# Two-layer modulated gated feed-forward and recurrent-mixer stack with RMS norms

A Trainium2 kernel in raw Bass, and a series of changes to it. Each change is traced through the code, then its result is given.

The kernel runs two layers, each a gated feed-forward part, a mixing part and a second feed-forward part, over 512 columns that hold two streams of 256, of which one is left at the end of the last layer. SP streams weight slots through a four-row ring; ACT makes `w_hi`, DVE makes `w_lo`, and PE multiplies, with `raw_in`, `hi_ready`, `lo_ready` and `slot_done` ordering the ring. Beside this, 16 modulation vectors are built inside the up and down stages: ACT starts an accumulator, DVE adds the other pieces, the pool folds it across partitions with accumulating DMAs, DVE transposes and sums it into `ada_sums`, and ACT copies the sums into `mods`. The pool turns `mods` into norm gains, shifts and gates. All ordering between engines is by explicit semaphore counts.

## The inputs

The reference program's inputs, by name, type and shape:

~~~text
x: float32 [1, 256, 1024]
c: float32 [1, 1024]
ctx: float32 [1, 256, 1024]
c_ctx: float32 [1024]
w_ada: float32 [2, 1024, 9216]
b_ada: float32 [2, 9216]
ffn1_norm_g: float32 [2, 1024]
ffn1_w_in: float32 [2, 1024, 5632]
ffn1_w_out: float32 [2, 2816, 1024]
mix_norm_g: float32 [2, 1024]
w_in_mix: float32 [2, 1024, 2048]
lru_conv_w: float32 [2, 4, 512]
lru_conv_b: float32 [2, 512]
lru_w_r: float32 [2, 2, 8, 64, 64]
lru_b_r: float32 [2, 2, 512]
lru_w_i: float32 [2, 2, 8, 64, 64]
lru_b_i: float32 [2, 2, 512]
lru_lambda: float32 [2, 2, 512]
sgu_norm_g: float32 [2, 512]
sgu_w: float32 [2, 4, 128, 128]
sgu_b: float32 [2, 4, 128]
w_out_mix: float32 [2, 1024, 1024]
ffn2_norm_g: float32 [2, 1024]
ffn2_w_in: float32 [2, 1024, 5632]
ffn2_w_out: float32 [2, 2816, 1024]
final_norm_g: float32 [1024]
~~~

## The kernel

This version passes the check below. Parts that the changes do not touch are left out, as marked.

~~~python
from contextlib import ExitStack
import numpy as np
import concourse.bass as bass
from concourse import mybir
F32 = mybir.dt.float32
F32R = mybir.dt.float32r
ACT = mybir.ActivationFunctionType
ALU = mybir.AluOpType
AX_X = mybir.AxisListType.X
P = 128
D = 1024
KD = D // P
SEQ = 256
T = 512
DFF = 2816
KF = DFF // P
DEPTH = 2
LT = 4
NMOD = 9
EPS = 1e-6
RING = 4
SLOT = 8 * P
UP_SLOTS = 2 * KF
DOWN_SLOTS = 24
IN_SLOTS = 16
OUT_SLOTS = 8
LAYER_SLOTS = 2 * (UP_SLOTS + DOWN_SLOTS) + IN_SLOTS + OUT_SLOTS
SLOTS = DEPTH * LAYER_SLOTS
ADA_ORDER = [(0, 2), (0, 3), (0, 4), (0, 5), (0, 6), (0, 7), (0, 8), (1, 0), (1, 1), (1, 2),
             (1, 3), (1, 4), (1, 5), (1, 6), (1, 7), (1, 8)]
assert sorted(ADA_ORDER) == [(l, m) for l in range(DEPTH) for m in range(NMOD)][2:]
UP_MODS = {(0, 0): 4, (0, 1): 3, (1, 0): 3, (1, 1): 0}
DOWN_MODS = {(0, 0): 2, (0, 1): 2, (1, 0): 2, (1, 1): 0}
RING_FROM = 4
TURN_LAG = 10
TURN_BY = UP_SLOTS - 7
FOLD_AT = (1, 4)
GATE_LAG = 3
GATE_HIGH_AT = (1, 2, 5, 7)
GATE_LOW_AT = (0, 1, 5, 7)
SIDE = 3
SWEEP_LAG = 2
X_PIECES = 4
WARM_UP = 2
SUMS_DIRECT = 2
ADA_RING = 2
OUT_PIECES = (slice(0, 1), slice(1, 3), slice(3, 6))
OUT_LAST = slice(6, 8)
LAT0 = 112
Y_ORDER = [(0, 1, 2, 3, 4, 5, 6, 7), (0, 1, 2, 4, 5, 6, 7, 3)]
C_CVEC = 0
C_BADA = C_CVEC + KD * 2
C_GAIN = C_BADA + DEPTH * NMOD * KD
C_CONV = C_GAIN + (DEPTH * 3 + 1) * KD
C_BR = C_CONV + DEPTH * 5 * LT
C_BI = C_BR + DEPTH * 2 * LT
C_LAM = C_BI + DEPTH * 2 * LT
C_SGU = C_LAM + DEPTH * 2 * LT
N_PAR = C_SGU + DEPTH * LT
def schedule():
    at, slot, mod, ffn, tile = {}, 0, 0, 0, 0
    for l in range(DEPTH):
        for i, part in enumerate(("ffn0", "mix", "ffn1")):
# ... lines 64 to 70 left out
            else:
                f = int(part[3])
                at[l, "up", f] = dict(slot=slot, mod=mod, ffn=ffn, mods=UP_MODS[l, f], first=RING_FROM)
                slot += UP_SLOTS
                mod += UP_MODS[l, f]
                at[l, "down", f] = dict(slot=slot, mod=mod, ffn=ffn, tile=tile, mods=DOWN_MODS[l, f], first=0)
                slot += DOWN_SLOTS
                mod += DOWN_MODS[l, f]
                ffn += 1
# ... lines 80 to 82 left out
AT = schedule()
def build(nc, x_t, params, head_w, ada_w, weights, gate_w, sgu_w, sgu_b, out):
    with ExitStack() as ctx:
        def sb(name, shape, dt=F32, scope=ctx):
            return scope.enter_context(nc.sbuf_tensor(name, shape, dt))
        def sem(name):
            return ctx.enter_context(nc.semaphore(name))
        res = sb("res", [P, KD, T])
        with ExitStack() as down_scope:
            down_acc = [sb(f"down_acc{i}", [P, 2, D], F32, down_scope) for i in range(2)]
        with ExitStack() as end_scope:
            final = sb("final", [P, KD, SEQ], F32, end_scope)
        z_hi = sb("z_hi", [P, KD, T], F32R)
        z_lo = sb("z_lo", [P, KD, T], F32R)
        raw = sb("raw", [P, RING, SLOT])
        w_hi = sb("w_hi", [P, RING, SLOT], F32R)
        w_lo = sb("w_lo", [P, RING, SLOT], F32R)
        ada_raw = sb("ada_raw", [P, ADA_RING, D])
        bd = ada_raw.rearrange("p r (b c) -> p (r b) c", c=P)
        ada_turned = sb("ada_turned", [P, 2 * KD, 32])
        ada_sums = sb("ada_sums", [P, 2, 2 * KD])
        scr = sb("scr", [P, 3, T])
        mods = sb("mods", [P, DEPTH * NMOD * KD, 2])
        n_gain = sb("n_gain", [P, DEPTH * 3, KD, 2])
        n_shift = sb("n_shift", [P, DEPTH * 3, KD, 2])
        gates = sb("gates", [P, DEPTH * 3, KD, 2])
        par = sb("par", [P, N_PAR])
        c_cols = sb("c_cols", [P, KD, 32])
        ident = sb("ident", [P, P])
        ones = sb("ones", [P, P])
        lam_t = sb("lam_t", [P, 6, DEPTH * 2 * LT])
        half_b = sb("half_b", [P, 2, DEPTH * 2 * LT])
        tok = sb("tok", [P, 4])
# ... lines 116 to 140 left out
        def over(name):
            with ExitStack() as scope:
                return sb(name, [P, SLOT], F32R, scope)
        ahead_hi, ahead_lo = [None] * 3, [None] * 3
        ahead_hi[1] = over("w_hi_row5")
        l_s = sb("l_s", [P, 4, T])
# ... lines 147 to 161 left out
            ahead_hi[0] = sb("w_hi_row4", [P, SLOT], F32R, y_scope)
            ahead_lo[0] = sb("w_lo_row4", [P, SLOT], F32R, y_scope)
        v_n = sb("v_n", [P, 4, 512])
        with ExitStack() as gate_scope:
            bd_high = sb("bd_high", [P, 16, P], F32R, gate_scope)
        y_sgu = sb("y_sgu", [P, LT, T])
        xpad = sb("xpad", [P, 2, 2, SEQ + 3])
        xc = sb("xc", [P, LT, T])
        bd_low = sb("bd_low", [P, 16, P], F32R)
        ws = sb("ws", [P, LT, P])
        bs = sb("bs", [P, LT, P])
        inverse = scr[:, 0, SEQ:T]
        ada_rows = ada_turned.rearrange("p b r -> p (b r)")
        bank = [ctx.enter_context(nc.psum_tensor(f"bank{i}", [P, 512], F32)) for i in range(8)]
        pa, po, p_ada, p_misc = bank[0:4], bank[4:6], bank[6], bank[7]
        x_bank = pa[0:3] + po[1:2]
        def ss_bank(n, s):
            return ((po[0], pa[3]) if n == 0 else (p_misc, po[0]))[s]
        def spread_bank(n, s):
            return ((po[1], pa[3]) if n == 0 else (po[1], p_misc))[s]
        raw_in = [sem(f"raw_in{i}") for i in range(RING)]
        ada_in = [sem(f"ada_in{i}") for i in range(ADA_RING)]
        hi_ready, lo_ready, slot_done = sem("hi_ready"), sem("lo_ready"), sem("slot_done")
        acc_first, acc_done = sem("acc_first"), sem("acc_done")
        halves_folded, own_moved, quarters_folded = sem("halves_folded"), sem("own_moved"), sem("quarters_folded")
        turned, summed, mods_ready = sem("turned"), sem("summed"), sem("mods_ready")
        head_in = [sem(f"head_in{i}") for i in range(KD)]
        head_sum, head_mm, head_turned = sem("head_sum"), sem("head_mm"), sem("head_turned")
        x_in = [sem(f"x_in{i}") for i in range(X_PIECES)]
        par_in, out_done, mix_in, bd_in = sem("par_in"), sem("out_done"), sem("mix_in"), sem("bd_in")
        const_ready, cvec_ready = sem("const_ready"), sem("cvec_ready")
        prepped, pool_chain, dve_chain, act_chain = sem("prepped"), sem("pool_chain"), sem("dve_chain"), sem("act_chain")
        silu_ready, hid_ready = sem("silu_ready"), sem("hid_ready")
        hid_hi_ready, hid_lo_ready = sem("hid_hi_ready"), sem("hid_lo_ready")
        res_ready, sq_ready, sqsum_ready = sem("res_ready"), sem("sq_ready"), sem("sqsum_ready")
        lat_done, res_lat_ready, sq_lat_ready = sem("lat_done"), sem("res_lat_ready"), sem("sq_lat_ready")
        total_ready = sem("total_ready")
# ... lines 199 to 213 left out
        COLS = (slice(0, SEQ), slice(SEQ, T))
        LATENT, CONTEXT, BOTH = (COLS[0], COLS[0]), (COLS[1], COLS[1]), (slice(0, T), slice(0, T))
        ALONE = (COLS[0], slice(LAT0, LAT0 + SEQ))
        def all_of(n_streams):
            return BOTH if n_streams == 2 else ALONE
        def y_of(l):
            return (y_hi_alone, y_lo_alone, COLS[0]) if l == DEPTH - 1 else (y_hi, y_lo, slice(0, T))
        def y_count(l, k):
            return KD * l + Y_ORDER[l].index(k) + 1
        def row_cols(n, s):
            return COLS[s] if streams(dft(n)) == 2 else ALONE[1]
        HID0 = 2
        MODS0 = 1
        HID_LO0 = 1
        def dft(n):
            return SEQ if n >= 5 else T
        def gate_banks(l, u):
            return pa[2:4] if l == DEPTH - 1 and u % 2 else [p_ada, p_misc]
        def streams(width):
            return 1 if width == SEQ else 2
        def halves(n):
            return sum(streams(dft(i)) for i in range(n))
        def ring_piece(at, t):
            m, k = divmod(t - at["first"], KD)
            return (at["mod"] + m, k) if 0 <= m < at["mods"] else None
        def turn_of(at, t):
            for m in range(at["mods"]):
                if t == min(at["first"] + KD * m + TURN_LAG, TURN_BY):
                    return at["mod"] + m
            return None
        def acc_count(mod, k, st):
            return mod * 2 * (KD - 1) + (k - 1) * 2 + st + 1
        def quarter(g):
            first = (g % 2) * D + (g // 2) * 512
            return slice(first, first + 512)
        def acc_of(at, mod):
            return (down_acc if at["first"] == 0 else up_acc)[(mod - at["mod"]) % 2]
        def pieces(n):
            both = range(streams(dft(n)))
            return [(k, s) for k in range(KD) for s in both] if n == 0 else [(k, s) for s in both for k in range(KD)]
        def z_piece(n, k, s):
            return KD * halves(n) + pieces(n).index((k, s)) + 1
        def split_rows(n):
            return () if n == 0 or streams(dft(n)) == 1 else (6, 7) if n % 3 == 2 else (7,)
        def split_before(n):
            return sum(len(split_rows(i)) for i in range(n))
        def pool_sums(n):
            return sum(6 if len(split_rows(i)) < 2 else 5 for i in range(1, n + 1))
        def tail_bank(d, s, n):
            if n % 3 == 2 and d < 2:
                return (p_ada, p_misc)[d]
            if n == 3 * DEPTH - 1 and d in (4, 5):
                return pa[d - 4]
            return po[d % 2] if s == 0 or d not in split_rows(n) else pa[3] if d == KD - 1 else p_ada
        @block.sync
        def _(sp):
            def slot_dma(s, r):
                if isinstance(s, int) and s >= SLOTS:
                    return
                if not isinstance(s, int) or s >= RING:
                    sp.wait_ge(lo_ready, s - (RING - 1))
                src = weights[s] if isinstance(s, int) else weights[bass.ds(s, 1)].rearrange("a p n -> p (a n)")
                sp.dma_start(raw[:, r, :], src).then_inc(raw_in[r], 16)
            def piece_dma(at, t):
                row = ring_piece(at, t)
# ... lines 279 to 289 left out
            def stage(base):
                def body(i):
                    for q in range(4):
                        slot_dma(base + 8 + i * 4 + q, q)
                return body
# ... lines 295 to 300 left out
            for i in range(X_PIECES):
                rows = slice(i * KD // X_PIECES, (i + 1) * KD // X_PIECES)
                sp.dma_start(res[:, rows, :], x_t[:, rows, :]).then_inc(x_in[i], 16)
            sp.dma_start(par[:], params).then_inc(par_in, 16)
            for k in range(KD):
# ... lines 306 to 311 left out
            for l in range(DEPTH):
                for f in range(2):
# ... lines 314 to 322 left out
                    for t in range(DOWN_SLOTS):
                        piece_dma(down, t + ADA_RING)
                        slot_dma(down["slot"] + 8 + t, t % RING)
                        if f == 0 and t == KD * down["mods"]:
                            sp.wait_ge(acc_done, acc_count(down["mod"] + down["mods"] - 1, KD - 1, 1))
                            for a in range(2):
                                sp.dma_start(bd[64 * a:64 * a + 64, :, 64 * a:64 * a + 64], gate_w[l, a]).then_inc(bd_in, 16)
                    if f == 0:
                        sp.wait_ge(slot_done, down["slot"] + DOWN_SLOTS)
                        sp.dma_start(ws[:], sgu_w[l]).then_inc(mix_in, 16)
                        sp.dma_start(bs[:], sgu_b[l].partition_broadcast(P)).then_inc(mix_in, 16)
# ... lines 334 to 338 left out
                        for i in range(2):
                            body(IN_SLOTS // 4 + i)
            def out_dma(rows):
                sp.dma_start(out[:, rows, :], final[:, rows, :]).then_inc(out_done, 16)
            for i, rows in enumerate(OUT_PIECES):
                sp.wait_ge(final_ready, i + 1)
# ... lines 345 to 349 left out
        def _(pe):
            def product(bank, blk, r, x_hi, x_lo, k, part, start, stop, ahead=None):
                c = slice(blk * P, (blk + 1) * P)
                to, at = part
# ... lines 354 to 357 left out
                return m
            def sums(dst, src, s, start, stop):
                for j in range(2):
                    m = 2 * s + j
# ... lines 362 to 370 left out
            def throwaway(n, bank, width=P):
                for i in range(n):
                    pe.matmul(bank[:, 0:width].rearrange("p (m j) -> p m j", j=P), ident[:],
                              ident[:].unsqueeze(1).to_broadcast([P, width // P, P]), start=True, stop=True)
# ... lines 375 to 398 left out
            def norm_spread(n, s):
                pe.wait_ge(rstd_ready, halves(n) + s + 1)
                spread(spread_bank(n, s), s).then_inc(bcast_done, 1)
            def norm(n):
                norm_sums(n, 0)
                throwaway(2, pa[SIDE])
                norm_spread(n, 0)
                if n == 3 * DEPTH:
                    spread(pa[0], 0).then_inc(again_done, 1)
                if n < 3 * DEPTH:
                    throwaway(3, pa[SIDE])
# ... lines 410 to 493 left out
            def up_stage(l, f):
                at = AT[l, "up", f]
                n = 3 * l + 2 * f
                part = all_of(streams(dft(n)))
                def slot(i, p):
                    q = p % 4
                    j2 = at["ffn"] * KF + i * 2 + p // 2
                    pe.wait_ge(lo_ready, at["slot"] + i * 4 + p + 1)
                    if q % 2 == 0:
                        pe.wait_ge(hid_ready, HID0 - 1 + j2)
                    for k in range(KD):
                        m = product(pa[q], k, q, z_hi, z_lo, k, part, k == 0, k == KD - 1)
                    m.then_inc(slot_done, 1)
                pe.wait_ge(hid_ready, HID0 + at["ffn"] * KF)
                first_slots(n, at["slot"], pa[0:SIDE])
                for p in range(SIDE, 4):
                    slot(0, p)
                if at["mods"]:
                    for t in range(4, UP_SLOTS):
                        slot(t // 4, t % 4)
                else:
                    with pe.Fori(1, UP_SLOTS // 4) as i:
                        for p in range(4):
                            slot(i, p)
# ... lines 518 to 627 left out
                def block(d, k):
                    ahead = d - 4 if l == DEPTH - 1 and 4 <= d < 7 else None
                    return product(tail_bank(d, 0, n), k, d % RING, high, low, k, (cols, cols), k == order[0], k == order[-1], ahead)
# ... lines 631 to 640 left out
                def slot(d):
                    begin(d)
                    for k in order:
                        m = block(d, k)
                    m.then_inc(slot_done, 1)
# ... lines 646 to 713 left out
        def _(act):
            def split_hi(s, r):
                if isinstance(s, int) and s >= SLOTS:
                    return
                if isinstance(s, int):
                    act.wait_ge(raw_in[r], 16 * (s // RING + 1))
                act.activation(w_hi[:, r, :], raw[:, r, :], ACT.Copy).then_inc(hi_ready, 1)
            def square_free(d, n):
                if n and d >= 3 and d <= 1 + pool_sums(n) - pool_sums(n - 1):
                    act.wait_ge(sqsum_ready, pool_sums(n - 1) + d - 2)
# ... lines 724 to 730 left out
            def square_half(d, n, s):
                if s == 0:
                    act.wait_ge(sqsum_ready, pool_sums(n - 1) + d - 2)
                    act.wait_ge(res_lat_ready, split_before(n) + split_rows(n).index(d) + 1)
                else:
                    act.wait_ge(res_ready, HID0 + KD * (n - 1) + d + 1)
                act.activation(scr[:, d % 2, COLS[s]], res[:, d, COLS[s]], ACT.Square).then_inc(
                    sq_ready if s else sq_lat_ready, 1)
            def by_gain(d):
                g = C_GAIN + 3 * DEPTH * KD + d
                act.activation(res[:, d, 0:SEQ], res[:, d, 0:SEQ], ACT.Copy, scale=par[:, g:g + 1]).then_inc(gain_ready, 1)
            def root(n):
                act.wait_ge(ss_done, halves(n) + 1)
                act.activation(tok[:, 0:2], ss_bank(n, 0)[:, 0:2], ACT.Sqrt, bias=eps, scale=1.0 / D).then_inc(var_ready, 1)
            def norm(n, base):
                if n == 3 * DEPTH:
                    root(n)
                    act.wait_ge(again_done, 1)
                    act.activation(inverse, pa[0][:, 0:SEQ], ACT.Copy).then_inc(inverse_ready, 1)
                    return
                def z_high(k, s):
                    act.wait_ge(zt_ready, z_piece(n, k, s))
                    act.activation(z_hi[:, k, row_cols(n, s)], scr[:, k % 3, COLS[s]], ACT.Identity,
                                   bias=n_shift[:, n, k, s:s + 1]).then_inc(z_hi_ready, 1)
                if not split_rows(n):
                    for k, s in pieces(n):
                        z_high(k, s)
                        if n == 3 * DEPTH - 1 and k == 4:
                            split_hi(base + 3, 3)
                        if n == 0 and s == 1:
                            for q in {0: (1,), 1: (2,), 6: (3,)}.get(k, ()):
                                split_hi(q, q)
                        if n == 0 and s == 1 and k == 4:
                            act.wait_ge(lam_ready, 1)
                            act.activation(lam_t[:, 1, :], lam_t[:, 0, :], ACT.Exp, scale=-1.0).then_inc(lam_ready, 1)
                    act.activation(warm[:], ones[:, 0:1], ACT.Silu)
                    return
                def weight(q):
                    act.wait_ge(slot_done, base - 3 + q)
                    split_hi(base + q, q)
                for d in split_rows(n):
                    square_half(d, n, 0)
                if split_rows(n)[0] == 7:
                    weight(1)
                    z_high(0, 0)
                    z_high(1, 0)
                    weight(2)
                    z_high(2, 0)
                    z_high(3, 0)
                    square_half(7, n, 1)
                else:
                    weight(2)
                    square_half(6, n, 1)
                    for k in range(4):
                        z_high(k, 0)
                    square_half(7, n, 1)
                for k in range(4, KD):
                    z_high(k, 0)
                weight(3)
                for k in range(KD):
                    z_high(k, 1)
            def ring_acts(at, t):
                row = ring_piece(at, t)
                if row is not None and row[1] == 0:
                    mod = row[0]
                    act.wait_ge(ada_in[0], 16 * (mod * KD // ADA_RING + 1))
                    if mod >= 2:
                        act.wait_ge(summed, mod - 1)
                    for st in range(2):
                        act.activation(acc_of(at, mod)[:, st, :], ada_raw[:, 0, :], ACT.Copy,
                                       scale=c_cols[:, 0, st:st + 1]).then_inc(acc_first, 1)
                mod = turn_of(at, t - 1)
                if mod is not None:
                    act.wait_ge(summed, mod + 1)
                    src = ada_sums[:, mod % 2, :].rearrange("p (b j) -> p b j", j=4)
                    for g in range(4):
                        rows = slice(mod * KD + 4 * (g // 2), mod * KD + 4 * (g // 2) + 4)
                        for j in range(4):
                            act.activation(mods[32 * j:32 * j + 32, rows, g % 2], src[32 * g:32 * g + 32, :, j],
                                           ACT.Copy).then_inc(mods_ready, 1)
            def up_stage(l, f):
                at = AT[l, "up", f]
                w = dft(3 * l + 2 * f)
                for t in range(UP_SLOTS):
                    q, jj = t % 4, t // 2
                    j = at["ffn"] * KF + jj
                    act.wait_ge(slot_done, at["slot"] + t + 1)
                    split_hi(at["slot"] + t + 4, q)
                    if q % 2 == 0:
                        act.activation(scr[:, q // 2, 0:w], pa[q][:, 0:w], ACT.Silu).then_inc(silu_ready, 1)
                    else:
                        act.wait_ge(hid_ready, HID0 + 1 + j)
                        act.activation(h_hi[:, jj, all_of(streams(w))[1]], scr[:, 2, 0:w], ACT.Copy).then_inc(hid_hi_ready, 1)
                    ring_acts(at, t)
            def down_stage(l, f):
                at = AT[l, "down", f]
                n = 3 * l + 2 * f + 1
                for q in range(DOWN_SLOTS - (3 if split_rows(n) else 0)):
                    act.wait_ge(slot_done, at["slot"] + q + 1)
                    if q == DOWN_SLOTS - 1:
                        square(KD - 1, n)
                    split_hi(at["slot"] + q + 4, q % 4)
                    if q % 3 == 2 and q < DOWN_SLOTS - 1:
                        square(q // 3, n)
                    if n == 3 * DEPTH and q == 5:
# ... lines 836 to 839 left out
                    ring_acts(at, q)
                norm(n, at["slot"] + DOWN_SLOTS)
            def gate_hi(t):
                if t >= 2:
                    act.wait_ge(gate_mm, 2 * (t - 1))
                act.wait_ge(xc_ready, t + 1)
                act.activation(xc_high[:, t % 2, :], xc[:, t, :], ACT.Copy).then_inc(split_hi_ready, 1)
            def weight_ahead(slot, i):
                act.wait_ge(raw_in[i], 16 * (slot // RING + 1))
                if i > 0:
                    act.wait_ge(scan_ready, 4 * (DEPTH - 1) + 3)
                act.activation(ahead_hi[i][:], raw[:, i, :], ACT.Copy).then_inc(hi_ready, 1)
            def in_stage(l):
                at = AT[l, "in"]
                wl = SEQ if l == DEPTH - 1 else T
                ns = wl // SEQ
                if l == 0:
                    act.wait_ge(bd_in, 32)
                    act.wait_ge(bd_zero, 1)
                    for t in range(LT):
                        act.activation(bd_high[:, t::LT, :], bd[:, t::LT, :], ACT.Copy).then_inc(split_hi_ready, 1)
                for q in range(IN_SLOTS):
                    act.wait_ge(slot_done, at["slot"] + q + 1)
                    kind, t = q // 4, q % 4
                    if kind == 0:
# ... lines 865 to 869 left out
                        act.activation(xpad[:, t % 2, :, 2:2 + SEQ], x_bank[t].rearrange("p (s n) -> p s n", s=2),
                                       ACT.Copy).then_inc(copy_ready, 1)
                    if kind == 2:
                        act.activation(gl[:, t, 0:wl], po[t % 2][:, 0:wl], ACT.Copy).then_inc(copy_ready, 1)
                    if l == 0 and q == GATE_HIGH_AT[0]:
                        gate_hi(0)
# ... lines 876 to 915 left out
                    for k in rows.get(q, ()):
# ... lines 917 to 922 left out
                        high, _, cols = y_of(l)
                        act.activation(high[:, k, cols], src[:, k % 4, 0:wl], ACT.Copy).then_inc(y_hi_ready, 1)
            def out_stage(l):
                at = AT[l, "out"]
# ... lines 927 to 974 left out
        def _(dve):
            chain = [0]
            def link(ins):
                chain[0] += 1
                ins.then_inc(dve_chain, 1)
                dve.wait_ge(dve_chain, chain[0])
            def split_lo(s, r):
                if isinstance(s, int) and s >= SLOTS:
                    return
                dve.wait_ge(hi_ready, s + 1)
                dve.tensor_tensor(w_lo[:, r, :], raw[:, r, :], w_hi[:, r, :].bitcast(F32), ALU.subtract).then_inc(lo_ready, 1)
            def ada_turn(at, mod):
                turned_rows = acc_of(at, mod).rearrange("p s n -> p (s n)")[:, 0:512]
                dve.wait_ge(quarters_folded, 64 * (mod + 1))
                dve.transpose(turned_rows, ada_rows[:]).then_inc(turned, 1)
                dve.wait_ge(turned, mod + 1)
                if mod >= 2:
                    dve.wait_ge(mods_ready, MODS0 + 16 * (mod - 1))
                dve.tensor_reduce(ada_sums[:, mod % 2, :], turned_rows.rearrange("p (b r) -> p b r", r=32),
                                  AX_X, ALU.add).then_inc(summed, 1)
            def residual(n, d, s, ready):
                if d == 0 and s == 0:
                    dve.wait_ge(prepped, 2 * n - 1)
                m = dve.scalar_tensor_tensor(res[:, d, COLS[s]], tail_bank(d, s, n)[:, COLS[s]], gates[:, n - 1, d, s:s + 1],
                                             res[:, d, COLS[s]], ALU.mult, ALU.add)
                if ready is not None:
                    m.then_inc(ready, 1)
            def add_square(n, d):
                w = dft(n)
                dve.wait_ge(sq_ready, KD * n + d + 1)
                if d > 1:
                    dve.wait_ge(sqsum_ready, pool_sums(n - 1) + d - 1)
                dve.tensor_tensor(scr[:, 2, 0:w], scr[:, 2, 0:w], scr[:, d % 2, 0:w], ALU.add).then_inc(sqsum_ready, 1)
            def residual_row(n, d):
                both = streams(dft(n)) == 2
                residual(n, d, 0, None if both else res_ready)
                if both:
                    residual(n, d, 1, res_ready)
            def norm(n, base):
                w = dft(n)
                if n == 0:
                    first = SUMS_DIRECT
                    for d in range(first + 1, KD):
                        dve.wait_ge(sq_ready, d + 1)
                        if d > first + 1:
                            dve.wait_ge(head_sum, d - first - 1)
                        dve.tensor_tensor(scr[:, 2, :], head_sq[:, first, :] if d == first + 1 else scr[:, 2, :], head_sq[:, d, :],
                                          ALU.add).then_inc(head_sum, 1)
                def variance(s):
                    dve.wait_ge(ss_done, halves(n) + s + 1)
                    dve.tensor_scalar(tok[:, 2 * s:2 * s + 2], ss_bank(n, s)[:, 0:2], 1.0 / D, EPS,
                                      ALU.mult, ALU.add).then_inc(var_ready, 1)
# ... lines 1027 to 1056 left out
                if n == 3 * DEPTH:
                    dve.wait_ge(bcast_done, halves(n) + 1)
                    for rows in OUT_PIECES:
                        dve.wait_ge(gain_ready, rows.stop)
                        dve.tensor_tensor(final[:, rows, :], res[:, rows, 0:w],
                                          spread_bank(n, 0)[:, 0:w].unsqueeze(1).to_broadcast([P, rows.stop - rows.start, w]),
# ... lines 1063 to 1071 left out
                def z_low(k, s):
                    dve.wait_ge(z_hi_ready, z_piece(n, k, s))
                    dve.scalar_tensor_tensor(z_lo[:, k, row_cols(n, s)], scr[:, k % 3, COLS[s]], n_shift[:, n, k, s:s + 1],
                                             z_hi[:, k, row_cols(n, s)].bitcast(F32), ALU.add, ALU.subtract).then_inc(z_ready, 1)
                def head_turn(b):
# ... lines 1077 to 1086 left out
                    if b == KD - 1:
                        m.then_inc(mods_ready, MODS0)
                        dve.wait_ge(mods_ready, MODS0)
                    else:
                        link(m)
# ... lines 1092 to 1125 left out
            def ring_adds(at, t):
# ... lines 1127 to 1133 left out
                for st in range(2):
# ... lines 1135 to 1138 left out
                    dve.scalar_tensor_tensor(acc[:, st, :], ada_raw[:, u % ADA_RING, :], c_cols[:, k, st:st + 1],
                                             acc[:, st, :], ALU.mult, ALU.add).then_inc(acc_done, 1)
            def ring_turn(at, t):
                mod = turn_of(at, t)
                if mod is not None:
                    ada_turn(at, mod)
            def up_stage(l, f):
                at = AT[l, "up", f]
                w = dft(3 * l + 2 * f)
                def slot(i, p):
                    q = p % 4
                    s = at["slot"] + i * 4 + p
                    dve.wait_ge(slot_done, s + 1)
                    if q % 2 == 1:
                        jj = i * 2 + p // 2
                        j = at["ffn"] * KF + jj
                        dve.wait_ge(silu_ready, j + 1)
                        dve.wait_ge(hid_lo_ready, HID_LO0 + j)
                        dve.tensor_tensor(scr[:, 2, 0:w], scr[:, q // 2, 0:w], pa[q][:, 0:w], ALU.mult).then_inc(hid_ready, 1)
                    split_lo(s + 4, q)
                    if q % 2 == 1:
                        dve.wait_ge(hid_hi_ready, j + 1)
                        hid = slice(jj, jj + 1) if isinstance(jj, int) else bass.ds(jj, 1)
                        dve.tensor_tensor(h_lo[:, hid, all_of(streams(w))[1]].rearrange("p a n -> p (a n)"), scr[:, 2, 0:w],
                                          h_hi[:, hid, all_of(streams(w))[1]].rearrange("p a n -> p (a n)").bitcast(F32),
                                          ALU.subtract).then_inc(hid_lo_ready, 1)
                for t in range(UP_SLOTS):
                    ring_turn(at, t)
                    ring_adds(at, t)
                    slot(t // 4, t % 4)
                    if at["slot"] + t == 0:
                        softplus()
# ... lines 1171 to 1194 left out
            def gate_lo(t):
                dve.wait_ge(split_hi_ready, LT + t + 1)
                dve.tensor_tensor(xc_low[:, t % 2, :], xc[:, t, :], xc_high[:, t % 2, :].bitcast(F32),
                                  ALU.subtract).then_inc(split_lo_ready, 1)
# ... lines 1199 to 1247 left out
            def weight_ahead(slot, i):
                dve.wait_ge(hi_ready, slot + 1)
                dve.tensor_tensor(ahead_lo[i][:], raw[:, i, :], ahead_hi[i][:].bitcast(F32), ALU.subtract).then_inc(lo_ready, 1)
            def tail(l, wl):
                base = AT[l, "in"]["slot"]
                def out_lo(i):
                    dve.wait_ge(slot_done, base + 13 + i)
                    split_lo(base + 16 + i, i)
# ... lines 1256 to 1344 left out
                    def output_row(d):
                        dve.wait_ge(slot_done, at["slot"] + d + 1)
                        residual_row(n, d)
# ... lines 1348 to 1368 left out
            def lam_abs():
                dve.wait_ge(par_in, 16)
                link(dve.tensor_scalar(lam_t[:, 0, :], lam, -1.0, None, ALU.mult))
                dve.tensor_tensor(lam_t[:, 0, :], lam_t[:, 0, :], lam, ALU.max).then_inc(lam_ready, 1)
            def softplus():
# ... lines 1374 to 1386 left out
                dve.tensor_scalar(half_b[:, 0, :], par[:, C_BR:C_BR + DEPTH * 2 * LT], 0.5, None, ALU.mult)
                dve.tensor_scalar(half_b[:, 1, :], par[:, C_BI:C_BI + DEPTH * 2 * LT], 0.5, None, ALU.mult).then_inc(lam_ready, 1)
            dve.memset(eps, EPS)
            dve.memset(mhalf[:, 0:4], -0.5).then_inc(hid_ready, HID0)
# ... lines 1391 to 1401 left out
        def _(pool):
            chain = [0]
            def link(ins):
                chain[0] += 1
                ins.then_inc(pool_chain, 1)
                pool.wait_ge(pool_chain, chain[0])
            def bias_of(l, m):
                c = C_BADA + (l * NMOD + m) * KD
                return par[:, c:c + KD].unsqueeze(2).to_broadcast([P, KD, 2])
            def prep_norm(l, i):
                n = 3 * l + i
                at = [ADA_ORDER.index((l, 3 * i + j)) for j in range(2)]
                pool.wait_ge(mods_ready, MODS0 + 16 * (max(at) + 1))
                a, b = at[0] * KD, at[1] * KD
                pool.tensor_tensor(n_shift[:, n, :, :], mods[:, a:a + KD, :], bias_of(l, 3 * i), ALU.add)
                link(pool.tensor_tensor(n_gain[:, n, :, :], mods[:, b:b + KD, :], bias_of(l, 3 * i + 1), ALU.add))
                link(pool.tensor_scalar(n_gain[:, n, :, :], n_gain[:, n, :, :], 1.0, None, ALU.add))
                g = C_GAIN + n * KD
                pool.tensor_tensor(n_gain[:, n, :, :], n_gain[:, n, :, :],
                                   par[:, g:g + KD].unsqueeze(2).to_broadcast([P, KD, 2]), ALU.mult).then_inc(prepped, 1)
            def prep_gate(l, i):
                n = 3 * l + i
                at = ADA_ORDER.index((l, 3 * i + 2))
                pool.wait_ge(mods_ready, MODS0 + 16 * (at + 1))
                a = at * KD
                link(pool.tensor_tensor(gates[:, n, :, :], mods[:, a:a + KD, :], bias_of(l, 3 * i + 2), ALU.add))
                pool.tensor_scalar(gates[:, n, :, :], gates[:, n, :, :], 1.0 if i == 1 else 0.5, None,
                                   ALU.mult).then_inc(prepped, 1)
            def fold(at, mod):
                acc = acc_of(at, mod)
                low, high = slice(0, 64), slice(64, P)
                pool.wait_ge(acc_done, acc_count(mod, KD - 1, 1))
                pool.dma_start(acc[low, :, 0:512], acc[high, :, 0:512], accum_op=ALU.add).then_inc(halves_folded, 16)
                pool.dma_start(acc[high, :, 512:D], acc[low, :, 512:D], accum_op=ALU.add).then_inc(halves_folded, 16)
                pool.wait_ge(halves_folded, 32 * (mod + 1))
                acc = acc.rearrange("p s n -> p (s n)")
                if mod > 0:
                    pool.wait_ge(turned, mod)
                for g in range(4):
                    own = slice(32 * g, 32 * g + 32)
                    pool.dma_start(ada_rows[own, :], acc[own, quarter(g)]).then_inc(own_moved, 16)
                pool.wait_ge(own_moved, 64 * (mod + 1))
                for g in range(4):
                    own, other = slice(32 * g, 32 * g + 32), slice(32 * (g ^ 1), 32 * (g ^ 1) + 32)
                    pool.dma_start(ada_rows[own, :], acc[other, quarter(g)], accum_op=ALU.add).then_inc(quarters_folded, 16)
            def norm(n):
                w = dft(n)
                down = AT[(n - 1) // 3, "down", (n - 1) % 3 // 2] if n % 3 != 2 and n else None
                for d in range(1, 1 + pool_sums(n) - pool_sums(n - 1) if n not in (0, 3 * DEPTH - 1) else 1):
                    pool.wait_ge(sq_ready, KD * n + d + 1)
                    if d > 1:
                        pool.wait_ge(sqsum_ready, pool_sums(n - 1) + d - 1)
                    pool.tensor_tensor(scr[:, 2, 0:w], scr[:, 2, 0:w], scr[:, d % 2, 0:w], ALU.add).then_inc(sqsum_ready, 1)
                    if down is not None and d in FOLD_AT[:down["mods"]]:
                        fold(down, down["mod"] + FOLD_AT.index(d))
                if n == 3 * DEPTH:
                    pool.wait_ge(gain_ready, OUT_LAST.stop)
                    pool.wait_ge(inverse_ready, 1)
                    pool.tensor_tensor(final[:, OUT_LAST, :], res[:, OUT_LAST, 0:w],
                                       inverse.unsqueeze(1).to_broadcast([P, OUT_LAST.stop - OUT_LAST.start, w]),
                                       ALU.mult).then_inc(final_last_ready, 1)
                    return
                if n == 0:
                    pool.wait_ge(var_ready, 2)
                    pool.tensor_tensor(tokr[:], tok[:], mhalf[:, 0:4], ALU.pow).then_inc(rstd_ready, 2)
                    return
                for s in range(streams(w) if n < 3 * DEPTH - 1 else 0):
                    m = slice(2 * s, 2 * s + 2)
                    pool.wait_ge(var_ready, halves(n) + s + 1)
                    pool.tensor_tensor(tokr[:, m], tok[:, m], mhalf[:, m], ALU.pow).then_inc(rstd_ready, 1)
            def in_stage(l):
                m4 = (SEQ if l == DEPTH - 1 else T) // P
                pool.wait_ge(vvar_ready, l + 1)
                link(pool.tensor_scalar(tok[:, 0:m4], bn2[:, 0:m4, 1], EPS, None, ALU.add))
                link(pool.tensor_tensor(tokr[:, 0:m4], tok[:, 0:m4], mhalf[:, 0:m4], ALU.pow))
                link(pool.tensor_tensor(tok[:, 0:m4], bn2[:, 0:m4, 0], tokr[:, 0:m4], ALU.mult))
                pool.tensor_scalar(tok[:, 0:m4], tok[:, 0:m4], -1.0, None, ALU.mult).then_inc(vrstd_ready, 1)
            def zero_blocks(l):
                pool.wait_ge(slot_done, AT[l, "in"]["slot"])
                pool.memset(xpad[:, :, :, 0:2], 0.0)
                pool.memset(xpad[:, :, :, 2 + SEQ:3 + SEQ], 0.0).then_inc(pad_zero, 1)
                pool.wait_ge(pad_zero, l + 1)
                link(pool.memset(bd[0:64, :, 64:P], 0.0))
                pool.memset(bd[64:P, :, 0:64], 0.0).then_inc(bd_zero, 1)
                pool.wait_ge(bd_zero, l + 1)
            pool.memset(c_cols[:], 0.0)
            pool.memset(ones[:], 1.0)
            link(pool.memset(ident[:], 0.0))
            pool.affine_select(out=ident[:], in_=ident[:], compare_op=ALU.not_equal, fill=1.0, base=0,
                               pattern=[[-1, P]], channel_multiplier=1).then_inc(const_ready, 1)
            pool.wait_ge(par_in, 16)
            link(pool.tensor_scalar(base_gain[:], par[:, C_BADA + KD:C_BADA + 2 * KD], 1.0, None, ALU.add))
            pool.tensor_tensor(base_gain[:], base_gain[:], par[:, C_GAIN:C_GAIN + KD], ALU.mult).then_inc(base_gain_ready, 1)
            norm(0)
            for l in range(DEPTH):
                up = AT[l, "up", 0]
                for m in range(3):
                    fold(up, up["mod"] + m)
                prep_gate(l, 0)
                prep_norm(l, 1)
                for m in range(3, up["mods"]):
                    fold(up, up["mod"] + m)
                norm(3 * l + 1)
                zero_blocks(l)
                prep_gate(l, 1)
                prep_norm(l, 2)
                in_stage(l)
                norm(3 * l + 2)
                up = AT[l, "up", 1]
                for m in range(up["mods"]):
                    fold(up, up["mod"] + m)
                prep_gate(l, 2)
                if l == 0:
                    prep_norm(1, 0)
                norm(3 * l + 3)
def _weight_stream(w_in, w_out, w_in_mix, w_out_mix):
    parts = []
    def columns(w):
        n = w.shape[1] // P
        return w.reshape(KD, P, n, P).transpose(2, 1, 0, 3).reshape(n, P, SLOT)
    for f in range(2):
        up = w_in[f].reshape(KD, P, 2, KF, P).transpose(3, 2, 1, 0, 4).reshape(UP_SLOTS, P, SLOT)
        down = np.zeros((KD, P, 24, P), w_out[f].dtype)
        down[:, :, :KF] = w_out[f].reshape(KF, P, KD, P).transpose(2, 1, 0, 3)
        down = down.reshape(KD, P, 3, SLOT).transpose(0, 2, 1, 3).reshape(DOWN_SLOTS, P, SLOT)
        parts += [up, down]
        if f == 0:
            w = LT * P
# ... lines 1530 to 1533 left out
def _columns(a):
    a = np.asarray(a)
    return a.reshape(-1, P).T
def kernel(**inputs):
# ... lines 1538 to 1542 left out
    gains = np.stack([t["ffn1_norm_g"], t["mix_norm_g"], t["ffn2_norm_g"]], axis=1)
    conv = np.concatenate([t["lru_conv_w"], t["lru_conv_b"][:, None]], axis=1)
    params = np.concatenate([_columns(a) for a in (
        cvec, t["b_ada"], gains, t["final_norm_g"], conv, t["lru_b_r"], t["lru_b_i"], t["lru_lambda"],
# ... lines 1547 to 1561 left out
    args = [nc.dram_tensor(k, v.shape, F32, kind="ExternalInput").ap() for k, v in arrays.items()]
    out = nc.dram_tensor("out", (P, KD, SEQ), F32, kind="ExternalOutput").ap()
# ... lines 1564 to 1567 left out
~~~

## The check

Each version is built for the chip and then run in the instruction-level simulator with its race detector on. The run must end, and the outputs must be finite and agree with the reference within bounds. A version can fail by a data race (a PSUM bank conflict among them), a semaphore race, a deadlock, NaN or inf, wrong values, a read of memory that it has not written, or a refusal by the build. The simulator fills memory that was never written with NaN and refuses most reads of bytes that still belong to an earlier tile.

## Change 1, to the kernel above

~~~diff
--- before.py
+++ after.py
@@ -171,7 +171,6 @@
         ws = sb("ws", [P, LT, P])
         bs = sb("bs", [P, LT, P])
         inverse = scr[:, 0, SEQ:T]
-        ada_rows = ada_turned.rearrange("p b r -> p (b r)")
         bank = [ctx.enter_context(nc.psum_tensor(f"bank{i}", [P, 512], F32)) for i in range(8)]
         pa, po, p_ada, p_misc = bank[0:4], bank[4:6], bank[6], bank[7]
         x_bank = pa[0:3] + po[1:2]
@@ -183,7 +182,7 @@
         ada_in = [sem(f"ada_in{i}") for i in range(ADA_RING)]
         hi_ready, lo_ready, slot_done = sem("hi_ready"), sem("lo_ready"), sem("slot_done")
         acc_first, acc_done = sem("acc_first"), sem("acc_done")
-        halves_folded, own_moved, quarters_folded = sem("halves_folded"), sem("own_moved"), sem("quarters_folded")
+        halves_folded, quarters_folded = sem("halves_folded"), sem("quarters_folded")
         turned, summed, mods_ready = sem("turned"), sem("summed"), sem("mods_ready")
         head_in = [sem(f"head_in{i}") for i in range(KD)]
         head_sum, head_mm, head_turned = sem("head_sum"), sem("head_mm"), sem("head_turned")
@@ -795,7 +794,7 @@
                     mod = row[0]
                     act.wait_ge(ada_in[0], 16 * (mod * KD // ADA_RING + 1))
                     if mod >= 2:
-                        act.wait_ge(summed, mod - 1)
+                        act.wait_ge(turned, 4 * (mod - 1))
                     for st in range(2):
                         act.activation(acc_of(at, mod)[:, st, :], ada_raw[:, 0, :], ACT.Copy,
                                        scale=c_cols[:, 0, st:st + 1]).then_inc(acc_first, 1)
@@ -984,14 +983,15 @@
                 dve.wait_ge(hi_ready, s + 1)
                 dve.tensor_tensor(w_lo[:, r, :], raw[:, r, :], w_hi[:, r, :].bitcast(F32), ALU.subtract).then_inc(lo_ready, 1)
             def ada_turn(at, mod):
-                turned_rows = acc_of(at, mod).rearrange("p s n -> p (s n)")[:, 0:512]
+                acc = acc_of(at, mod).rearrange("p s n -> p (s n)")
                 dve.wait_ge(quarters_folded, 64 * (mod + 1))
-                dve.transpose(turned_rows, ada_rows[:]).then_inc(turned, 1)
-                dve.wait_ge(turned, mod + 1)
+                for g in range(4):
+                    own = slice(32 * g, 32 * g + 32)
+                    dve.transpose(ada_turned[own, :, :].rearrange("p b r -> p (b r)"), acc[own, quarter(g)]).then_inc(turned, 1)
+                dve.wait_ge(turned, 4 * (mod + 1))
                 if mod >= 2:
                     dve.wait_ge(mods_ready, MODS0 + 16 * (mod - 1))
-                dve.tensor_reduce(ada_sums[:, mod % 2, :], turned_rows.rearrange("p (b r) -> p b r", r=32),
-                                  AX_X, ALU.add).then_inc(summed, 1)
+                dve.tensor_reduce(ada_sums[:, mod % 2, :], ada_turned[:], AX_X, ALU.add).then_inc(summed, 1)
             def residual(n, d, s, ready):
                 if d == 0 and s == 0:
                     dve.wait_ge(prepped, 2 * n - 1)
@@ -1435,15 +1435,19 @@
                 pool.dma_start(acc[high, :, 512:D], acc[low, :, 512:D], accum_op=ALU.add).then_inc(halves_folded, 16)
                 pool.wait_ge(halves_folded, 32 * (mod + 1))
                 acc = acc.rearrange("p s n -> p (s n)")
-                if mod > 0:
-                    pool.wait_ge(turned, mod)
-                for g in range(4):
-                    own = slice(32 * g, 32 * g + 32)
-                    pool.dma_start(ada_rows[own, :], acc[own, quarter(g)]).then_inc(own_moved, 16)
-                pool.wait_ge(own_moved, 64 * (mod + 1))
                 for g in range(4):
                     own, other = slice(32 * g, 32 * g + 32), slice(32 * (g ^ 1), 32 * (g ^ 1) + 32)
-                    pool.dma_start(ada_rows[own, :], acc[other, quarter(g)], accum_op=ALU.add).then_inc(quarters_folded, 16)
+                    pool.dma_start(acc[own, quarter(g)], acc[other, quarter(g)], accum_op=ALU.add).then_inc(quarters_folded, 16)
+            def spread_mods(mod):
+                pool.wait_ge(summed, mod + 1)
+                at = ada_sums[:, mod % 2, :].rearrange("p (b j) -> p b j", j=4)
+                for g in range(4):
+                    rows = slice(mod * KD + 4 * (g // 2), mod * KD + 4 * (g // 2) + 4)
+                    for j in range(4):
+                        pool.tensor_copy(mods[32 * j:32 * j + 32, rows, g % 2], at[32 * g:32 * g + 32, :, j]).then_inc(mods_ready, 1)
+            def ring_mod(at, mod):
+                fold(at, mod)
+                spread_mods(mod)
             def norm(n):
                 w = dft(n)
                 down = AT[(n - 1) // 3, "down", (n - 1) % 3 // 2] if n % 3 != 2 and n else None
~~~

The change drops `ada_rows` and `own_moved`, folds the quarters inside `acc`, transposes each quarter into `ada_turned`, counts `turned` by four, and defines `spread_mods` and `ring_mod`. Two things are to be checked: whether the four accumulating DMAs on `quarter(g)` read no bytes that another of them writes, and whether ACT's wait on `turned` in `ring_acts` covers every read of the accumulator it overwrites.

`quarter(g)` gives columns 0:512, 1024:1536, 512:1024 and 1536:2048 of the flattened `acc` for g = 0 to 3. DMA 0 writes partitions 0–31 and reads 32–63; DMA 1 does the reverse in its own columns. DMAs 2 and 3 pair partitions 64–95 and 96–127 in theirs. The four column ranges are disjoint, so no DMA reads bytes that another writes, and the `halves_folded` wait precedes all four. The dropped wait on `turned` guarded `ada_rows`, which `fold` no longer writes. DVE turns a modulation before it makes the last addition of the next, for which the next fold waits, so the counts of `quarters_folded` do not mix.

`ring_acts` overwrites `acc_of(at, mod)`, last used within the stage by mod − 2. Its last readers are the fold DMAs and four transposes, which wait for those DMAs through `quarters_folded`; `tensor_reduce` now reads `ada_turned`. Four increments per modulation make `4 * (mod - 1)` once mod − 2 is turned. VectorE's queue is strict FIFO, as the PSUM page of the Trainium skill says, so no later transpose supplies that count.

ACT waits for `summed` one slot after each turn, before its next `split_hi`, and `split_lo` waits for that `hi_ready`. The reduction has therefore ended before the next turn rewrites `ada_turned`.

Verdict: it passes the check.

Result: the version passed the check.

## Change 2, on top of change 1

~~~diff
--- before.py
+++ after.py
@@ -798,15 +798,6 @@
                     for st in range(2):
                         act.activation(acc_of(at, mod)[:, st, :], ada_raw[:, 0, :], ACT.Copy,
                                        scale=c_cols[:, 0, st:st + 1]).then_inc(acc_first, 1)
-                mod = turn_of(at, t - 1)
-                if mod is not None:
-                    act.wait_ge(summed, mod + 1)
-                    src = ada_sums[:, mod % 2, :].rearrange("p (b j) -> p b j", j=4)
-                    for g in range(4):
-                        rows = slice(mod * KD + 4 * (g // 2), mod * KD + 4 * (g // 2) + 4)
-                        for j in range(4):
-                            act.activation(mods[32 * j:32 * j + 32, rows, g % 2], src[32 * g:32 * g + 32, :, j],
-                                           ACT.Copy).then_inc(mods_ready, 1)
             def up_stage(l, f):
                 at = AT[l, "up", f]
                 w = dft(3 * l + 2 * f)
@@ -1457,7 +1448,7 @@
                         pool.wait_ge(sqsum_ready, pool_sums(n - 1) + d - 1)
                     pool.tensor_tensor(scr[:, 2, 0:w], scr[:, 2, 0:w], scr[:, d % 2, 0:w], ALU.add).then_inc(sqsum_ready, 1)
                     if down is not None and d in FOLD_AT[:down["mods"]]:
-                        fold(down, down["mod"] + FOLD_AT.index(d))
+                        ring_mod(down, down["mod"] + FOLD_AT.index(d))
                 if n == 3 * DEPTH:
                     pool.wait_ge(gain_ready, OUT_LAST.stop)
                     pool.wait_ge(inverse_ready, 1)
@@ -1500,11 +1491,11 @@
             for l in range(DEPTH):
                 up = AT[l, "up", 0]
                 for m in range(3):
-                    fold(up, up["mod"] + m)
+                    ring_mod(up, up["mod"] + m)
                 prep_gate(l, 0)
                 prep_norm(l, 1)
                 for m in range(3, up["mods"]):
-                    fold(up, up["mod"] + m)
+                    ring_mod(up, up["mod"] + m)
                 norm(3 * l + 1)
                 zero_blocks(l)
                 prep_gate(l, 1)
@@ -1513,7 +1504,7 @@
                 norm(3 * l + 2)
                 up = AT[l, "up", 1]
                 for m in range(up["mods"]):
-                    fold(up, up["mod"] + m)
+                    ring_mod(up, up["mod"] + m)
                 prep_gate(l, 2)
                 if l == 0:
                     prep_norm(1, 0)
~~~

The change removes the copies into `mods` from ACT's `ring_acts` and has the pool make them, calling `ring_mod` wherever it called `fold`. Two things are to be checked: whether later readers of `mods` and the next writer of each `ada_sums` row wait for `mods_ready` counts covering the pool's copies, and whether the pool's wait on `summed` never holds back work that DVE needs to reach `ada_turn`.

Each `spread_mods` issues 16 copies, each raising `mods_ready` by one. `prep_gate(0, 0)` reads rows 0:8 and waits for 17, all of modulation 0; `prep_norm(0, 1)` waits for 49, which adds modulations 1 and 2. `ada_turn` waits for the copies of mod − 2 before rewriting row `mod % 2`. These byte dependences are covered. The wait on `summed` follows the quarter DMAs, and `ada_turn` otherwise waits for its own transposes and for older copies, so the pool holds back nothing that `ada_turn` itself waits for.

What is left is the pool against itself. Before `prep_gate(0, 0)` it has issued 48 copies, and a wait for 17 leaves those of modulations 1 and 2 open. A copy with g = 1 reads `ada_sums` on partitions 32–63 and, but for j = 1, writes `mods` on 32 others, so its Q7 cores cannot be on their own partitions on both sides. The `tensor_tensor` into `gates` spans 128 partitions, each core on its own 16.

The Trainium skill's GPSIMD page says consecutive Pool instructions do not hold the cores back. Two cores can be on one group of 16 partitions together, with no wait between them. `prep_norm(0, 1)` and the copies of modulation 3 are likewise unordered, but later in the program.

Verdict: it fails with a data race.

Result: the version failed with a data race.

~~~text
RaceCondition: Serialization hazard (Pool instruction with Q7 core 0 reading SBUF partitions 32-47 then Pool instruction with Q7 core 2 reading SBUF partitions 32-47): the earlier instruction is Pool instruction #70 and engine Pool is only synchronized with Pool instructions through #34 when the current instruction issues; two Q7 cores both reading, or both writing, the same 16 SBUF partitions at the same time can corrupt data and hang the Pool engine (seen on trn2 hardware). Make the Pool engine wait for the earlier instruction's completion before it issues the current one.
Earlier instruction:
I-14258 :  PL TensorCopy out=[dt.float32@mods_set+27681:[[288, 32], [2, 4]]] in=[dt.float32@ada_sums_set+1027:[[32, 32], [4, 4]]]  update:S[mods_ready]++1
Current instruction:
[cut]
~~~

## Change 3, on top of change 1

~~~diff
--- before.py
+++ after.py
@@ -798,15 +798,6 @@
                     for st in range(2):
                         act.activation(acc_of(at, mod)[:, st, :], ada_raw[:, 0, :], ACT.Copy,
                                        scale=c_cols[:, 0, st:st + 1]).then_inc(acc_first, 1)
-                mod = turn_of(at, t - 1)
-                if mod is not None:
-                    act.wait_ge(summed, mod + 1)
-                    src = ada_sums[:, mod % 2, :].rearrange("p (b j) -> p b j", j=4)
-                    for g in range(4):
-                        rows = slice(mod * KD + 4 * (g // 2), mod * KD + 4 * (g // 2) + 4)
-                        for j in range(4):
-                            act.activation(mods[32 * j:32 * j + 32, rows, g % 2], src[32 * g:32 * g + 32, :, j],
-                                           ACT.Copy).then_inc(mods_ready, 1)
             def up_stage(l, f):
                 at = AT[l, "up", f]
                 w = dft(3 * l + 2 * f)
@@ -1445,6 +1436,7 @@
                     rows = slice(mod * KD + 4 * (g // 2), mod * KD + 4 * (g // 2) + 4)
                     for j in range(4):
                         pool.tensor_copy(mods[32 * j:32 * j + 32, rows, g % 2], at[32 * g:32 * g + 32, :, j]).then_inc(mods_ready, 1)
+                pool.wait_ge(mods_ready, MODS0 + 16 * (mod + 1))
             def ring_mod(at, mod):
                 fold(at, mod)
                 spread_mods(mod)
@@ -1457,7 +1449,7 @@
                         pool.wait_ge(sqsum_ready, pool_sums(n - 1) + d - 1)
                     pool.tensor_tensor(scr[:, 2, 0:w], scr[:, 2, 0:w], scr[:, d % 2, 0:w], ALU.add).then_inc(sqsum_ready, 1)
                     if down is not None and d in FOLD_AT[:down["mods"]]:
-                        fold(down, down["mod"] + FOLD_AT.index(d))
+                        ring_mod(down, down["mod"] + FOLD_AT.index(d))
                 if n == 3 * DEPTH:
                     pool.wait_ge(gain_ready, OUT_LAST.stop)
                     pool.wait_ge(inverse_ready, 1)
@@ -1500,11 +1492,11 @@
             for l in range(DEPTH):
                 up = AT[l, "up", 0]
                 for m in range(3):
-                    fold(up, up["mod"] + m)
+                    ring_mod(up, up["mod"] + m)
                 prep_gate(l, 0)
                 prep_norm(l, 1)
                 for m in range(3, up["mods"]):
-                    fold(up, up["mod"] + m)
+                    ring_mod(up, up["mod"] + m)
                 norm(3 * l + 1)
                 zero_blocks(l)
                 prep_gate(l, 1)
@@ -1513,7 +1505,7 @@
                 norm(3 * l + 2)
                 up = AT[l, "up", 1]
                 for m in range(up["mods"]):
-                    fold(up, up["mod"] + m)
+                    ring_mod(up, up["mod"] + m)
                 prep_gate(l, 2)
                 if l == 0:
                     prep_norm(1, 0)
~~~

The change moves the copies into `mods` from ACT's `ring_acts` to the pool through `ring_mod`, and ends `spread_mods` with a wait on `mods_ready`. Two things are to be checked: whether the pool's waits on `summed` and `mods_ready` can always be met in its program order, and whether ACT's writes of `z_hi` stay ordered after the reads of `down_acc` without its wait on `summed`.

`spread_mods` waits for `summed` at mod + 1 after `fold` has issued its DMAs, and `ada_turn` needs those and the copies of mod − 2, which the pool has already awaited. Sixteen copies then bring `mods_ready` to `MODS0 + 16 * (mod + 1)`. Both waits can be met. For `z_hi`, `square_half(7, n, 0)` waits for the fifth `sqsum_ready` step of a down stage; the pool makes it after `ring_mod` at d = 4 has seen `summed`, so the reads of `down_acc` are over.

A third place decides. For layer 0 the pool runs `prep_gate(0, 0)`, `prep_norm(0, 1)`, then `ring_mod` for modulation 3. `prep_norm` ends with a `tensor_tensor` into `n_gain` over 128 partitions that raises only `prepped`. The next waits are `acc_done` 56, `halves_folded` 128 and `summed` 4, none of which its completion feeds.

By the Trainium skill's GPSIMD page, a core starts the next instruction while others still write. The copy with g = 0, j = 1 reads `ada_sums` partitions 0–31, which cores 0 and 1 own, and writes `mods` partitions 32–63, so core 0 can write 32–47 while core 2, which owns them, still writes `n_gain` there. Two cores writing one group of partitions are unordered.

Verdict: it fails with a data race.

Result: the version failed with a data race.

~~~text
RaceCondition: Serialization hazard (Pool instruction with Q7 core 2 writing SBUF partitions 32-47 then Pool instruction with Q7 core 0 writing SBUF partitions 32-47): the earlier instruction is Pool instruction #84 and engine Pool is only synchronized with Pool instructions through #83 when the current instruction issues; two Q7 cores both reading, or both writing, the same 16 SBUF partitions at the same time can corrupt data and hang the Pool engine (seen on trn2 hardware). Make the Pool engine wait for the earlier instruction's completion before it issues the current one.
Earlier instruction:
I-14280 :  PL TensorTensor wait:S[pool_chain]>=5 out=[dt.float32@n_gain_set+16:[[96, 128], [1, 16]]] in=[dt.float32@n_gain_set+16:[[96, 128], [1, 16]], dt.float32@par_set+168:[[312, 128], [1, 8], [0, 2]]] op=AluOpType.mult  update:S[prepped]++1
[cut]
~~~
